# A change to a kernel

A Trainium2 kernel in Tile. Each change is traced through the code before it is run; then its result is given, and at the end why.

## The inputs

From the reference program:

~~~python
D_MODEL = 1024
BATCH = 1
SEQ = 1024
DEPTH = 1
CTX_LEN = 256
GRID_W = 64
D_MIX = D_MODEL
W_A = D_MIX // 4
W_B = D_MIX // 4
W_C = D_MIX // 4
W_D = D_MIX - W_A - W_B - W_C
MLSTM_HEADS = 4
MLSTM_HD = W_A // MLSTM_HEADS
MLSTM_CHUNK = 64
SGU_GROUPS = 4
SGU_GD = W_B // SGU_GROUPS
SGU_CHUNK = 128
CONV_WIDTH = 31
CONV_PAD = CONV_WIDTH // 2
S5_P = 16
S5_GROUPS = W_D // S5_P
S5_N = 64
D_FF = -(-8 * D_MODEL // (3 * 256)) * 256
ALPHA = (2 * DEPTH) ** 0.25
BETA = (8 * DEPTH) ** -0.25
LN_EPS = 1e-5
OFF_B = 4 * W_A + 4 * MLSTM_HEADS
OFF_C = OFF_B + 2 * W_B
OFF_D = OFF_C + 2 * W_C
P_IN = OFF_D + W_D
kernel_name = 'hybrid_parallel_mlstm_sgu_conv_s5_dit'
_first_inputs = setup_inputs
_narrow_inputs = setup_inputs
~~~

The reference program's inputs, by name, type and shape:

~~~text
x: float32 [1, 1024, 1024]
c: float32 [1, 1024]
ctx: float32 [1, 256, 1024]
c_ctx: float32 [1024]
w_mod: float32 [1, 1024, 6144]
b_mod: float32 [1, 6144]
w_in: float32 [1, 1024, 2320]
mlstm_gate_bias: float32 [1, 16]
mlstm_norm_w: float32 [1, 256]
sgu_ln_w: float32 [1, 256]
sgu_ln_b: float32 [1, 256]
sgu_w: float32 [1, 4, 128, 128]
sgu_b: float32 [1, 4, 128]
conv_w: float32 [1, 31, 256]
conv_b: float32 [1, 256]
conv_ln_w: float32 [1, 256]
conv_ln_b: float32 [1, 256]
s5_a_re: float32 [1, 2, 16, 64]
s5_a_im: float32 [1, 2, 16, 64]
s5_log_dt: float32 [1, 2, 16]
s5_b_re: float32 [1, 16, 64, 16]
s5_b_im: float32 [1, 16, 64, 16]
s5_c_re: float32 [1, 16, 16, 64]
s5_c_im: float32 [1, 16, 16, 64]
s5_d: float32 [1, 256]
s5_glu_w: float32 [1, 256, 256]
s5_glu_b: float32 [1, 256]
w_out: float32 [1, 1024, 1024]
ln1_w: float32 [1, 1024]
ln1_b: float32 [1, 1024]
w_ffn_in: float32 [1, 1024, 5632]
w_ffn_out: float32 [1, 2816, 1024]
ln2_w: float32 [1, 1024]
ln2_b: float32 [1, 1024]
~~~

## The kernel

This version passes the check below. Parts that the changes do not touch are left out, as marked.

~~~python
import math
from contextlib import ExitStack
import numpy as np
import concourse.bass as bass
import concourse.tile as tile
from concourse import mybir
F32 = mybir.dt.float32
F32R = mybir.dt.float32r
I32 = mybir.dt.int32
AF = mybir.ActivationFunctionType
ALU = mybir.AluOpType
MUL, ADD, SUB, MAX, MIN = ALU.mult, ALU.add, ALU.subtract, ALU.max, ALU.min
MAGIC = 12582912.0
def bc(ap, shape):
    return ap.to_broadcast(shape)
class Env:
    pass
class Slices:
    def __init__(self, t):
        self.t, self.o = t, 0
    def __call__(self, shape, rows=128):
# ... lines 22 to 27 left out
        if len(shape) == 2:
            x = x.rearrange("p (a b) -> p a b", b=shape[1])
        elif len(shape) == 3:
            x = x.rearrange("p (a b c) -> p a b c", b=shape[1], c=shape[2])
        return x
def exp_acc(e, x, shape, cut):
    v = e.nc.vector
    xs, n, r, p, o = (cut(shape) for _ in range(5))
    b = cut(shape).bitcast(I32)
    v.tensor_scalar(xs, x, -100.0, 100.0, op0=MAX, op1=MIN)
    v.tensor_scalar(n, xs, 1.4426950408889634, MAGIC, op0=MUL, op1=ADD)
    v.tensor_scalar(n, n, MAGIC, None, op0=SUB)
# ... lines 40 to 42 left out
    for k in (720, 120, 24, 6, 2, 1):
        v.scalar_tensor_tensor(p, p, 1.0 / k, r, op0=ADD, op1=MUL)
    v.tensor_scalar(n, n, -127.0, 128.0, op0=MAX, op1=MIN)
    v.tensor_scalar(b, n, 127.0, 8388608.0, op0=ADD, op1=MUL)
    s = b.bitcast(F32)
    v.scalar_tensor_tensor(o, p, 1.0, s, op0=ADD, op1=MUL)
    return o, p, s
def s5_pre(e, pool, a_re, a_im, log_dt, b_re, b_im, c_re, c_im, d_skip):
# ... lines 51 to 82 stand in the diff
    def t16(n, keep=False):
        return pool.tile(C16, F32, name=n) if keep else cut([16])
    rd, th, k, ph = t16("s5rd"), t16("s5th"), t16("s5k"), t16("s5ph")
    v.tensor_tensor(rd, re, dt, op=MUL)
    v.tensor_tensor(th, im, dt, op=MUL)
    inv = 1.0 / (2 * math.pi)
    v.tensor_scalar(k, th, inv, MAGIC, op0=MUL, op1=ADD)
    v.tensor_scalar(k, k, MAGIC, None, op0=SUB)
# ... lines 91 to 93 left out
    v.scalar_tensor_tensor(ph, k, -C1, th, op0=MUL, op1=ADD)
# ... lines 95 to 97 left out
    hi, lo = t16("s5hi"), t16("s5lo")
    v.tensor_scalar(hi, ph, 3072.0, 3072.0, op0=ADD, op1=SUB)
    v.tensor_tensor(lo, ph, hi, op=SUB)
    S.hi8, S.lo8 = t16("s5hi8", True), t16("s5lo8", True)
    f8 = t16("s5f8")
    v.tensor_scalar(f8, ph, 8.0, None, op0=MUL)
    v.tensor_scalar(k, f8, MAGIC, MAGIC, op0=ADD, op1=SUB)
    v.tensor_tensor(f8, f8, k, op=SUB)
    v.tensor_scalar(S.hi8, f8, 3072.0, 3072.0, op0=ADD, op1=SUB)
    v.tensor_tensor(S.lo8, f8, S.hi8, op=SUB)
    PS = [128, 16, 9]
    lidx = bc(e.jrow[:, None, 0:9], PS)
    lx, f, n, q1, s1, s2 = (cut([16, 9]) for _ in range(6))
# ... lines 111 to 117 left out
    a.activation(s1, f, AF.Sin, scale=math.pi)
    a.activation(s2, f, AF.Sin, scale=math.pi / 2)
    S.pr, S.pi = pool.tile(PS, F32, name="s5pr"), pool.tile(PS, F32, name="s5pi")
    v.tensor_tensor(q1, s1, s1, op=MUL)
    v.tensor_tensor(n, s2, s2, op=MUL)
    v.tensor_scalar(n, n, -2.0, 1.0, op0=MUL, op1=ADD)
    v.scalar_tensor_tensor(n, s1, 2.0, n, op0=MUL, op1=MUL)
    v.tensor_tensor(S.pi, n, mag, op=MUL)
    v.tensor_scalar(n, q1, -2.0, 1.0, op0=MUL, op1=ADD)
    v.tensor_tensor(S.pr, n, mag, op=MUL)
    S.r8 = t16("s5r8", True)
# ... lines 129 to 145 left out
    v.tensor_tensor(ci, ci, t, op=SUB)
    v.tensor_tensor(ci, ci, dn, op=MUL)
    S.Bb = pool.tile([128, 2, 2, 8, 16], F32, name="s5Bb")
    BS = [128, 8, 16]
    tb = Slices(e.tmp([128, 128], "hs"))([8, 16])
    for d in range(2):
        crd, cid = bc(cr[:, d * 8:d * 8 + 8, None], BS), bc(ci[:, d * 8:d * 8 + 8, None], BS)
        v.tensor_tensor(S.Bb[:, d, 0], Bt[:, 0], crd, op=MUL)
        v.tensor_tensor(tb, Bt[:, 1], cid, op=MUL)
        v.tensor_tensor(S.Bb[:, d, 0], S.Bb[:, d, 0], tb, op=SUB)
# ... lines 156 to 162 stand in the diff
NP = 2
def s5_unit_tables(e, S, u, tp, wp):
    nc = e.nc
    v, a, pe = nc.vector, nc.scalar, nc.tensor
    P0 = u * NP
    WT = tp.tile([128, NP, 2, 2, 128], F32, name="s5W")
    V = tp.tile([128, 2, 2, NP, 9, 16], F32, name="s5V", bufs=2)
    WS = [128, NP, 8, 16]
    VS = [128, NP, 9, 16]
    for d in range(2):
        dp = slice(d * 8 + P0, d * 8 + P0 + NP)
        pr, pi = S.pr[:, dp, :], S.pi[:, dp, :]
# ... lines 175 to 178 left out
        prw, piw = bc(prw[:, :, :, None], WS), bc(piw[:, :, :, None], WS)
        Br, Bi = (bc(S.Bb[:, d, i, P0:P0 + NP, None, :], WS) for i in range(2))
        wr, wi, t1 = (wp.tile(WS, F32, name=f"s5t{x}", tag=f"s5t{x}") for x in "abc")
        v.tensor_tensor(wr, prw, Br, op=MUL)
        v.tensor_tensor(t1, piw, Bi, op=MUL)
        v.tensor_tensor(wr, wr, t1, op=SUB)
        v.tensor_tensor(wi, prw, Bi, op=MUL)
        t2 = wp.tile(WS, F32, name="s5tc", tag="s5tc")
        v.tensor_tensor(t2, piw, Br, op=MUL)
        v.tensor_tensor(wi, wi, t2, op=ADD)
        for pp in range(NP // 2):
            ps = e.ps_ax()
            for x in range(2):
                for ri, w in enumerate((wr, wi)):
                    pe.transpose(ps[:, (x * 2 + ri) * 128:(x * 2 + ri + 1) * 128],
                                 w[:, pp * 2 + x].rearrange("n s p -> n (s p)"), e.ident)
            a.copy(WT[:, pp * 2:pp * 2 + 2, d], ps.rearrange("p (x r n) -> p x r n", x=2, r=2))
        if d == 1:
            pr, pi = pr[:, :, 8::-1], pi[:, :, 8::-1]
        pr, pi = bc(pr[:, :, :, None], VS), bc(pi[:, :, :, None], VS)
        Cr, Ci = (bc(S.CT[:, i, P0:P0 + NP, None, :], VS) for i in range(2))
        t1, t2 = (wp.tile(VS, F32, name=f"s5t{x}", tag=f"s5t{x}") for x in "ab")
        v.tensor_tensor(t1, pr, Cr, op=MUL)
        v.tensor_tensor(t2, pi, Ci, op=MUL)
        v.tensor_tensor(V[:, d, 0], t1, t2, op=SUB)
        t1, t2 = (wp.tile(VS, F32, name=f"s5t{x}", tag=f"s5t{x}") for x in "ab")
        v.tensor_tensor(t1, pi, Cr, op=MUL)
# ... lines 206 to 217 stand in the diff
            P = pp * 2 + x
            for d in range(2):
                for ri in range(2):
                    pe.matmul(ps[0:32, (x * 2 + d) * 128:(x * 2 + d + 1) * 128],
                              lhsT=BD[:, d * 2 + ri, P, :],
                              rhs=V[:, d, ri, P, d:d + 8].rearrange("n l q -> n (l q)"),
                              start=(ri == 0), stop=(ri == 1))
        pv = ps[0:32].rearrange("p (x d l q) -> p x d l q", x=2, d=2, q=16)
        P2 = slice(pp * 2, pp * 2 + 2)
        a.copy(TT[:, P2, 7:15], pv[:, :, 0])
        a.copy(TT[:, P2, 0:7], pv[:, :, 1, 0:7])
        v.tensor_tensor(TT[:, P2, 7], TT[:, P2, 7], pv[:, :, 1, 7], op=ADD)
        v.tensor_tensor(TT[:, P2, 7], TT[:, P2, 7], S.dd[:, P0 + pp * 2:P0 + pp * 2 + 2], op=ADD)
    dr = e.dram.tile([32, NP, 240], F32, name="s5dr")
    e.dma(dr, TT.rearrange("p P l q -> p P (l q)"))
    M = tp.tile([128, NP, 2, 128], F32, name="s5M", bufs=2)
    for s in range(8):
        for gi in range(2):
            e.dma(M[s * 16:(s + 1) * 16, :, gi, :], dr[gi * 16:(gi + 1) * 16, :, (7 - s) * 16:(7 - s) * 16 + 128])
    Ec, Es = (tp.tile([128, 2, NP, 160], F32, name=f"s5E{x}") for x in "cs")
    for d in range(2):
        f, n = Es[:, d], wp.tile([128, NP, 160], F32, name="s5ta", tag="s5ta")
        for P in range(NP):
# ... lines 241 to 243 left out
        for P in range(NP):
# ... lines 245 to 247 left out
        a.activation(n, f, AF.Sin, scale=math.pi / 2)
        a.activation(f, f, AF.Sin, scale=math.pi)
# ... lines 250 to 252 left out
        a.activation(n, n, AF.Copy, scale=-4.0, bias=2.0)
# ... lines 254 to 262 left out
    for P in range(NP):
# ... lines 264 to 295 left out
        for gi in range(2):
# ... lines 297 to 305 left out
    for gi in range(2):
# ... lines 307 to 309 left out
def s5_out(e, Yg, y0, yT, gw, gb, wp):
# ... lines 311 to 318 left out
    for m in range(2):
        for half in range(2):
# ... lines 321 to 324 left out
            sg = e.tmp([128, 512], "hs")
# ... lines 326 to 347 left out
def mlstm_gates(e, Gk, page, kp):
    nc = e.nc
    v, a, pe = nc.vector, nc.scalar, nc.tensor
    G = Env()
    N = 104
# ... lines 353 to 359 left out
    ps = e.ps_ax()
# ... lines 361 to 369 left out
    I, F = IF[0:N, 0], IF[0:N, 1]
    t, b, av, A, lf = (cut([128], N) for _ in range(5))
    a.activation(t, F, AF.Abs)
    a.activation(t, t, AF.Exp, scale=-1.0)
# ... lines 374 to 376 left out
    v.tensor_tensor(av, I, b, op=SUB)
# ... lines 378 to 381 left out
    ps = e.ps_ax()
# ... lines 383 to 385 left out
    be, gm, m, mp, em = (rr[:, i] for i in range(5))
# ... lines 387 to 389 left out
    v.tensor_tensor(mp, be, rst, op=ADD)
    v.tensor_tensor_scan(m, mp, gm, NEG, op0=ADD, op1=MAX)
    v.tensor_tensor(mp[:, 1:N], m[:, 0:N - 1], rst[:, 1:N], op=ADD)
    v.memset(mp[:, 0:1], NEG)
    v.tensor_tensor(em, be, m, op=SUB)
    dr = t[0:1, 0:N]
    v.tensor_tensor(dr, em, mp, op=ADD)
    a.activation(dr, dr, AF.Exp)
    ps = e.ps_ax()
    pe.matmul(ps[0:N, 0:1], lhsT=em, rhs=e.one[0:1, 0:1], start=True, stop=True)
    pe.matmul(ps[0:N, 1:2], lhsT=mp, rhs=e.one[0:1, 0:1], start=True, stop=True)
    col = cut([2], N)
    v.tensor_copy(col, ps[0:N, 0:2])
    ps = e.ps_ax()
# ... lines 404 to 413 left out
    hl = kp.tile([128, 4, 128], F32R, name="mhl", tag="mD", bufs=2)
    hi, lo, nh, nl = (hl[0:N, i] for i in range(4))
    v.tensor_copy(hi, av)
    v.tensor_tensor(lo, av, hi.bitcast(F32), op=SUB)
# ... lines 418 to 420 left out
    for d in range(2):
# ... lines 422 to 430 left out
        for x, (s1, s2) in enumerate(((hi, nh), (lo, nl))):
            o = slice(x * 64, x * 64 + 40)
            v.tensor_copy(R(AL[o]), s1[q].bitcast(F32))
            src = s2[q].bitcast(F32)
            src = src if d == 0 else src[:, ::-1]
# ... lines 436 to 438 left out
    ps = e.ps_ax()
# ... lines 440 to 462 left out
        ps = bank()
# ... lines 464 to 474 left out
        ps = bank()
# ... lines 476 to 485 left out
def mlstm_chunk(e, G, c, qT, kT, vx, hb, wp):
# ... lines 487 to 489 left out
    S = [e.ps_ax() for _ in range(2)]
# ... lines 491 to 494 left out
    tmp = wp.tile([128, 2, 4, 65], F32, name="mtmp")
    I = [e.ps_ax() for _ in range(2)]
# ... lines 497 to 501 left out
    for d in range(2):
        i = 2 + c if d == 0 else 9 - c
        wi = G.TW[:, 1, d].rearrange("p (r h c) -> p r h c", r=2, h=2)
# ... lines 505 to 507 left out
    for d in range(2):
        i = 2 + c if d == 0 else 9 - c
        ps = e.ps_ax()
        m = e.mask[:, d, None, :]
        pe.matmul(ps, lhsT=e.identr, rhs=bc(m, [128, 4, 128]), start=True, stop=False)
        pe.matmul(ps, lhsT=bc(e.sel1[0:104, i:i + 1], [104, 128]), rhs=G.R[d][0:104].rearrange("p h t -> p (h t)"),
                  start=False, stop=False)
        pe.matmul(ps, lhsT=G.AL[d][0:104], rhs=bc(e.sel2[0:104, i * 4:i * 4 + 4, None], [104, 4, 128]),
                  start=False, stop=True)
        D = wp.tile([128, 4, 128], F32, name="mD", tag="mD", bufs=2)
        a.activation(D.rearrange("p h t -> p (h t)"), ps, AF.Exp)
        for hh in range(2):
            P = D[:, hh * 2:hh * 2 + 2]
            v.tensor_tensor(P, S[hh][:, 0:256].rearrange("p (r t) -> p r t", r=2), P, op=MUL)
        ps = e.ps_ax()
# ... lines 523 to 538 left out
def mlstm_norm(e, hb, sq, c0, nw, sig, yT, wp, NC=4):
# ... lines 540 to 554 left out
        ps = e.ps_ax()
# ... lines 556 to 561 left out
    ps = e.ps_ax()
# ... lines 563 to 565 left out
    ps = e.ps_ax()
# ... lines 567 to 572 left out
def ln_stats(e, srcs, wp, tag, n):
    v = e.nc.vector
    st = wp.tile([128, len(srcs), 6], F32, name=f"{tag}st")
# ... lines 576 to 591 left out
        ps = e.ps_ax()
# ... lines 593 to 602 left out
def conv_taps(e, ap, j, wc, bcol, acc):
    v = e.nc.vector
    v.tensor_scalar(acc, ap[:, :, 0:64], wc[:, j, 0:1], bcol[:, j:j + 1], op0=MUL, op1=ADD)
    for k in range(1, 31):
        v.scalar_tensor_tensor(acc, ap[:, :, k:k + 64], wc[:, j, k:k + 1], acc, op0=MUL, op1=ADD)
def conv_norm(e, y, q, lnw, lnb, wp):
    v, a, pe = e.nc.vector, e.nc.scalar, e.nc.tensor
    ps = e.ps_ax()
# ... lines 611 to 614 left out
    xn = e.tmp([128, 2, 256], "hs")
    for i in range(2):
        v.tensor_scalar(xn[:, i], ps[:, i * 256:(i + 1) * 256], mv[:, i, 0:1], mv[:, i, 1:2], op0=SUB, op1=MUL)
    ps = e.ps_ax()
# ... lines 619 to 621 left out
    for j in range(2):
        a.activation(y[:, j, q * 256:(q + 1) * 256], ps[:, j * 256:(j + 1) * 256], AF.Silu,
                     scale=lnw[:, j:j + 1], bias=lnb[:, j:j + 1])
D = 1024
DFF = 2816
NFF = DFF // 128
ALPHA = 2.0 ** 0.25
PASSES = ((0, 0), (0, 1), (1, 0))
CST = (("ident", 128), ("jrow", 160), ("dl16", 16), ("dl4", 4), ("rst", 104),
       ("sel1", 10), ("sel2", 40), ("maskf", 128), ("maskb", 128))
def const_table():
    c = mlstm_consts()
    c["ident"] = np.eye(128, dtype=np.float32)
    c["jrow"] = np.tile(np.arange(160, dtype=np.float32), (128, 1))
    c["dl16"] = np.tile(np.eye(16, dtype=np.float32), (8, 1))
    return np.ascontiguousarray(np.concatenate([c[n] for n, _ in CST], 1))
def body(tc, A, out):
    nc = tc.nc
    v, a, pe, gp = nc.vector, nc.scalar, nc.tensor, nc.gpsimd
    e = Env()
    e.nc, e.tc = nc, tc
    st = ExitStack()
    with st:
        cp = st.enter_context(tc.tile_pool(name="const", bufs=1))
        pg = st.enter_context(tc.tile_pool(name="pages", bufs=10))
        sg = st.enter_context(tc.tile_pool(name="stage", bufs=2))
        mmp = st.enter_context(tc.tile_pool(name="mm", bufs=3, space=bass.MemoryType.PSUM))
        axp = st.enter_context(tc.tile_pool(name="ax", bufs=5, space=bass.MemoryType.PSUM))
        e.dram = st.enter_context(tc.tile_pool(name="dram", bufs=2, space=bass.MemoryType.DRAM))
# ... lines 651 to 657 stand in the diff
                return gp.dma_start(o, i, allow_slow_non_contiguous=True)
            return gp.dma_start(o, i)
        e.dma = e_dma
        ccol = cp.tile([128, 16], F32, name="ccol")
        crow = cp.tile([16, 128], F32, name="crow")
        ld(crow[0:8], A["c"].rearrange("o (k p) -> (o k) p", p=128))
        ld(crow[8:16], A["c_ctx"].rearrange("(k p) -> k p", p=128))
        cst = cp.tile([128, sum(n for _, n in CST)], F32, name="cst")
        ld(cst, A["cst"])
        off, o = {}, 0
        for n, w in CST:
            off[n] = slice(o, o + w)
            o += w
        e.ident, e.jrow, e.dl16, e.dl4, e.rst = (cst[:, off[n]] for n in ("ident", "jrow", "dl16", "dl4", "rst"))
        oz = cp.tile([128, 2], F32, name="oz")
# ... lines 673 to 683 stand in the diff
        a.activation(ccol, ps[:, 0:16], AF.Silu)
        col, o = {}, 0
        for n, src, k0, nk in vec:
            nc.scalar.dma_start(vrow[o:o + nk], A[src].rearrange("o (k p) -> (o k) p", p=128)[k0:k0 + nk])
# ... lines 688 to 695 stand in the diff
        s5 = tc.alloc_tile_pool(name="s5", bufs=1)
        S = s5_pre(e, s5, *[A["s5_" + n] for n in ("a_re", "a_im", "log_dt", "b_re", "b_im", "c_re", "c_im", "d")])
        modc = cp.tile([128, 16, 2], F32, name="modc")
        mc = modc.rearrange("p (a j) s -> p a j s", a=2)
        b1 = col["b1"].rearrange("p (a j) -> p a j", a=2)
        def mod_cols(cg):
            pm = [e.ps_ax() for _ in range(2)]
            for kk in range(4):
                w = page([128, 2, 2, 512])
                for i in range(2):
                    k = kk * 2 + i
                    ld(w[:, i], wm[k * 128:(k + 1) * 128, 0:2 * D].rearrange("p (a c) -> p a c", a=2)[:, :, cg * 512:(cg + 1) * 512])
                for i in range(2):
                    k = kk * 2 + i
                    for j in range(2):
                        pe.matmul(pm[j][0:2], lhsT=cs[:, k, :], rhs=w[:, i, j], start=(k == 0), stop=(k == 7))
            ps = e.ps_ax()
            for j in range(2):
                mrow = e.tmp([128, 512], "hs")
                (a.copy if j else v.tensor_copy)(mrow[0:2], pm[j][0:2])
                for x in range(4):
                    pe.transpose(ps[:, (j * 4 + x) * 2:(j * 4 + x) * 2 + 2], mrow[0:2, x * 128:(x + 1) * 128], e.ident[0:2, 0:2])
            o = mc[:, :, cg * 4:(cg + 1) * 4]
            pv = ps[:, 0:16].rearrange("p (a x s) -> p a x s", a=2, s=2)
            for j in range(2):
                v.scalar_tensor_tensor(o[:, j], pv[:, j], float(j), bc(b1[:, j, cg * 4:(cg + 1) * 4, None], [128, 4, 2]),
# ... lines 722 to 728 stand in the diff
        mod_cols(0)
        cx = mx.tile([128, 2, D], F32, name="vx", tag="vx")
        ld(cx, A["ctx"][0].rearrange("(i p) d -> p i d", p=128))
        xs = []
        for i in range(4):
            if i == 1:
                mod_cols(1)
            x = page([128, 2, D]) if i else mx.tile([128, 2, D], F32, name="ap", tag="ap")
            ld(x, A["x"][0, i * 256:(i + 1) * 256].rearrange("(i p) d -> p i d", p=128))
            xs.append(x)
        hc = [page([128, 8, 256], F32R) for _ in range(2)]
        H = [[[None, None], [None, None]] for _ in range(2)]
        def hc_tile(k):
            ps = e.ps_ax()
            for i in range(2):
                pe.transpose(ps[:, i * 128:(i + 1) * 128], cx[:, i, k * 128:(k + 1) * 128], e.ident)
            split_mod(ps[:, 0:256], modc[:, 8 + k, 1:2], modc[:, k, 1:2], hc[0][:, k], hc[1][:, k])
        def h_tile(half, k):
            if k % 4 == 0:
                for hl in range(2):
                    H[hl][half][k // 4] = page([128, 4, 512], F32R)
            ps = e.ps_ax()
            for i in range(4):
                pe.transpose(ps[:, i * 128:(i + 1) * 128], xs[half * 2 + i // 2][:, i % 2, k * 128:(k + 1) * 128], e.ident)
            split_mod(ps, modc[:, 8 + k, 0:1], modc[:, k, 0:1], H[0][half][k // 4][:, k % 4], H[1][half][k // 4][:, k % 4])
# ... lines 754 to 756 left out
        for half in range(2):
            for k in range(8):
                h_tile(half, k)
        T0 = s5_unit_tables(e, S, 0, s5, s5)
        def wtile(srcs, nk, width, scale=None, pool_tag=None):
            raw = sg.tile([128, nk, width], F32, name="raw", tag="raw")
            o = 0
            for s in srcs:
                w = s.shape[-1]
                ld(raw[:, :, o:o + w], s.rearrange("(k p) w -> p k w", p=128))
                o += w
            hl = pool_tag([128, 2, nk, width], F32R) if pool_tag else \
                sg.tile([128, 2, nk, width], F32R, name="whl", tag="whl")
            if scale is not None:
                v.tensor_tensor(raw, raw, scale, op=MUL)
            with tc.high_priority():
                a.copy(hl[:, 0], raw)
# ... lines 774 to 785 stand in the diff
                        pe.matmul(cpt[:, 0:256], lhsT=W[:, wi, k, :], rhs=cps[hi][:, k, :], **f)
            return ps, cpt
        def projK(Ws, lhs, ps):
            for k in range(8):
                for n, (wi, hi) in enumerate(PASSES):
                    pe.matmul(ps, lhsT=lhs(hi, k), rhs=Ws[k // 4][:, wi, k % 4, :],
                              start=(k == 0 and n == 0), stop=(k == 7 and n == 2))
        lat = lambda t: (lambda hi, k: H[hi][t // 4][k // 4][:, k % 4, (t % 4) * 128:(t % 4 + 1) * 128])
        ctxl = lambda t: (lambda hi, k: hc[hi][:, k, t * 128:(t + 1) * 128])
        y = {}
        kxc = cp.tile([128, 2, 256], F32, name="kxc")
        vxc = cp.tile([128, 2, 4, 65], F32, name="vxc")
        Gk = cp.tile([128, 10, 16], F32, name="Gk")
        gbias = cp.tile([128, 16], F32, name="gbias")
        gp.dma_start(gbias, A["mlstm_gate_bias"].to_broadcast([128, 16]))
        kw = lambda kh: slice(kh * 512, kh * 512 + 512)
        def wvg():
            return [wtile([win[kw(kh), 512:768], win[kw(kh), 1024:1040]], 4, 272) for kh in range(2)]
        def evac_vg(ps, vdst, j):
            a.copy(vdst[:, :, 0:64], ps[:, 0:256].rearrange("p (h x) -> p h x", h=4))
            gp_ones(vdst)
# ... lines 807 to 830 stand in the diff
            projK(Wk, ctxl(j), ps[:, 0:256])
            a.activation(kxc[:, j], ps[:, 0:256], AF.Copy, scale=0.125)
        Wv = wvg()
        for j in range(2):
            ps = ps_mm()
# ... lines 836 to 841 stand in the diff
            zs = s5.tile([128, 8, 160], F32, name="s5zs", tag=("s5Yg", "s5V")[b], bufs=b + 1)
            ps, cps = projT(W, (0, 1), H, hc)
            a.copy(zs[:, :, 0:32], cps[:, 0:256].rearrange("p (c s) -> p s c", s=8))
            for h in range(2):
                a.copy(zs[:, :, 32 + h * 64:96 + h * 64], ps[h].rearrange("p (c s) -> p s c", s=8))
            gp.dma_start(zd[b], zs.rearrange("p s c -> p (s c)"))
            Ub = s5.tile([128, 8, 160], F32, name="s5U", bufs=2)
            zv = zd[b].rearrange("(g p) (s c) -> s p g c", g=8, s=8)
            for s in range(8):
                gp.dma_start(Ub[s * 16:(s + 1) * 16], zv[s])
            U.append(Ub)
        Ug = lambda g: U[g // 8][:, g % 8, :]
        Yg = s5.tile([128, 8, 256], F32, name="s5Yg", tag="s5Yg")
        NU = 8 // NP
        T = T0
        for u in range(NU):
# ... lines 858 to 864 stand in the diff
        s5.release()
        ap = mx.tile([128, 2, 16, 94], F32, name="ap", tag="ap")
        gp.memset(ap, 0.0)
        for j in range(2):
            ps, _ = projT(wtile([win[:, 1552 + j * 128:1552 + (j + 1) * 128]], 8, 128), (0, 1), H)
            for h in range(2):
                a.copy(ap[:, j, h * 8:h * 8 + 8, 15:79], ps[h].rearrange("p (r t) -> p r t", t=64))
# ... lines 872 to 880 stand in the diff
            ps = ps_mm()
            projK(Wv, lat(j), ps[:, 0:272])
            evac_vg(ps, vx[:, j], 2 + j)
        def latT(o, n0, func, **kw_):
            for b in range(2):
                ps, _ = projT(wtile([win[:, n0 + b * 128:n0 + (b + 1) * 128]], 8, 128), (0, 1), H)
                for h in range(2):
                    a.activation(o[:, b, h * 512:(h + 1) * 512], ps[h], func, **kw_)
            return o
        kT = latT(page([128, 2, 1024]), 256, AF.Copy, scale=0.125)
        pg2 = st.enter_context(tc.tile_pool(name="pages2", bufs=4, reuse_waits="tile"))
        page2 = lambda shape, dt=F32: pg2.tile(shape, dt, name="pg2", tag="pg2")
        mp = tc.alloc_tile_pool(name="mixers", bufs=1, side="right", reuse_waits="tile")
        cr = mp.tile([128, 434], F32R, name="cr")
        v.tensor_copy(cr[:, 0:128], e.ident)
# ... lines 896 to 908 stand in the diff
        qT = latT(page2([128, 2, 1024]), 0, AF.Copy)
        y["b"] = latT(page2([128, 2, 1024]), 1040, AF.Gelu_apprx_tanh)
        gv = page2([128, 8, 256])
        Wb = [wtile([win[kw(kh), 1296:1552]], 4, 256) for kh in range(2)]
        for j2 in range(4):
            ps = ps_mm()
            for i in range(2):
# ... lines 916 to 923 stand in the diff
        wsT, B = sgu_consts(e, wsl, col["glb"], bsb, mp.tile([128, 4, 128], F32, name="gw"), mp.tile([128, 2, 128], F32, name="gb"))
# ... lines 925 to 931 stand in the diff
                if c % 2 == 0:
                    hb = mp.tile([128, 2, 4, 64], F32, name="mhb")
# ... lines 934 to 970 stand in the diff
            v.tensor_scalar(mv[:, 1:2], mv[:, 1:2], 1e-5, None, op0=ADD)
            a.activation(mv[:, 1:2], mv[:, 1:2], AF.Sqrt)
            v.reciprocal(mv[:, 1:2], mv[:, 1:2])
            v.tensor_scalar(mv[:, 0:1], mv[:, 0:1], mv[:, 1:2], -1.0, op0=MUL, op1=MUL)
# ... lines 975 to 1026 stand in the diff
                    v.tensor_tensor(XN[t][:, i], XN[t][:, i], ab[:, 1], op=ADD)
            parts = [range(0, 4), range(4, 8), range(8, 12), range(12, 16), range(16, 19), range(19, 22)]
            def w2tile(part, cq, pool_tag=None):
                n = len(part)
                cs_ = slice(cq * 256, (cq + 1) * 256)
                return wtile([w2[part[0] * 128:(part[0] + n) * 128, cs_]], n, 256,
                             scale=bc(g2[:, None, cs_], [128, n, 256]), pool_tag=pool_tag)
# ... lines 1034 to 1040 stand in the diff
                        s = e.tmp([128, 512], "hs")
                        a.activation(s, pg_[h], AF.Silu)
                        sl.append(s)
                    pu, _ = projT(wtile([w1[:, DFF + f * 128:DFF + (f + 1) * 128]], 8, 128), (0, 1), H2, mm=e.ps_ax)
                    for h in range(2):
                        t_ = slice(h * 512, (h + 1) * 512)
                        v.tensor_tensor(sl[h], pu[h], sl[h], op=MUL)
                        a.copy(g[:, 0, t_], sl[h])
                        v.tensor_tensor(g[:, 1, t_], sl[h], g[:, 0, t_].bitcast(F32), op=SUB)
                    gT.append(g)
                n = len(part)
                def mm2(ps, W, t):
                    for fi in range(n):
                        for m, (wi, hi) in enumerate(PASSES):
                            pe.matmul(ps, lhsT=gT[fi][:, hi, t * 128:(t + 1) * 128], rhs=W[:, wi, fi, :],
                                      start=(fi == 0 and m == 0), stop=(fi == n - 1 and m == 2))
                if pi < len(parts) - 1:
                    for cq in range(4):
                        W = w2tile(part, cq)
                        for t2 in range(4):
                            ps = e.ps_ax().rearrange("p (i x) -> p i x", i=2)
                            for i in range(2):
                                mm2(ps[:, i], W, t2 * 2 + i)
                            y_ = XN[t2][:, :, cq * 256:(cq + 1) * 256]
# ... lines 1065 to 1071 stand in the diff
                        r = XN[t // 2][:, t % 2]
                        st6 = sg.tile([128, 2, 6], F32, name="l1s", tag="l1s")
                        for c in range(2):
                            ps = e.ps_ax()
                            for q in range(2):
                                mm2(ps[:, q * 256:(q + 1) * 256], Ws[c * 2 + q], t)
                            cs_ = slice(c * 512, (c + 1) * 512)
                            v.tensor_tensor(r[:, cs_], r[:, cs_], ps, op=ADD)
                            v.bn_stats(st6[:, c], r[:, cs_])
                        layer_norm(r, st6, r)
                        v.tensor_tensor(r, r, l2[:, 0], op=MUL)
                        v.tensor_tensor(r, r, l2[:, 1], op=ADD)
                        ld(out[0, t * 128:(t + 1) * 128, :], r)
_INS = ['x', 'c', 'ctx', 'c_ctx', 'w_mod', 'b_mod', 'w_in', 'mlstm_gate_bias', 'mlstm_norm_w',
        'sgu_ln_w', 'sgu_ln_b', 'sgu_w', 'sgu_b', 'conv_w', 'conv_b', 'conv_ln_w', 'conv_ln_b',
        's5_a_re', 's5_a_im', 's5_log_dt', 's5_b_re', 's5_b_im', 's5_c_re', 's5_c_im', 's5_d',
        's5_glu_w', 's5_glu_b', 'w_out', 'ln1_w', 'ln1_b', 'w_ffn_in', 'w_ffn_out', 'ln2_w', 'ln2_b']
_OUTS = [((1, 1024, 1024), 'float32')]
def kernel(**inputs):
# ... lines 1091 to 1099 left out
    shape, dtype = _OUTS[0]
# ... lines 1101 to 1105 left out
~~~

## The check

Each version is built for the chip and then run in the instruction-level simulator with its race detector on. The run must end, and the outputs must be finite and agree with the reference within bounds. A version can fail by a data race, a semaphore race, a deadlock, NaN or inf, wrong values, a read of memory that it has not written, or a refusal by the build. The simulator fills memory that was never written with NaN and refuses most reads of bytes that still belong to an earlier tile. Tile gives a tile its slot at its first write; tiles of one tag take their slots in the order in which the code first writes them, while other ready work may be reordered; a deadlock over slots is found when the kernel is built.

## Change 1, to the kernel above

~~~diff
--- before.py
+++ after.py
@@ -51,32 +51,38 @@
     nc = e.nc
     v, a, pe = nc.vector, nc.scalar, nc.tensor
     S = Env()
-    rows = e.tmp([128, 3, 128], "hs")
+    rows = e.tmp([16, 4, 128], "hs")
     ld = pool.tile([16, 2], F32, name="s5ld")
-    crow = e.tmp([128, 2, 128], "hs")
-    Bt = pool.tile([128, 2, 8, 16], F32, name="s5Bt")
-    dsk = pool.tile([32, 8], F32, name="s5dsk")
-    e.dma(rows[0:16, 0, :], a_re.rearrange("o d (P i) n -> (o d P) (i n)", i=2))
-    e.dma(rows[0:16, 1, :], a_im.rearrange("o d (P i) n -> (o d P) (i n)", i=2))
-    e.dma(ld, log_dt.rearrange("o d (P i) -> (o d P) i", i=2))
+    crow = e.tmp([128, 2, 2, 64], "hs")
+    Bt = pool.tile([128, 2, 8, 16], F32, name="s5Bt", tag="s5BD")
+    q = nc.scalar.dma_start
+    q(rows[:, 0], a_re.rearrange("o d (P i) n -> (o d P) (i n)", i=2))
+    q(rows[:, 1], a_im.rearrange("o d (P i) n -> (o d P) (i n)", i=2))
+    q(ld, log_dt.rearrange("o d (P i) -> (o d P) i", i=2))
+    q(rows[0:8, 3, 0:32], d_skip.rearrange("o (P x) -> (o P) x", x=32))
+    for i, x in enumerate((b_re, b_im)):
+        q(Bt[:, i], x.rearrange("o (P i) n p -> (i n) (o P) p", i=2))
     for i, x in enumerate((c_re, c_im)):
-        for P in range(8):
-            e.dma(crow[P * 16:(P + 1) * 16, i, :].rearrange("q (i n) -> q i n", i=2),
-                  x[0, 2 * P:2 * P + 2].rearrange("i q n -> q i n"))
-    for i, x in enumerate((b_re, b_im)):
-        e.dma(Bt[:, i], x.rearrange("o (P i) n p -> (i n) (o P) p", i=2))
-    e.dma(dsk, d_skip.rearrange("o (P x) -> x (o P)", x=32), slow=True)
-    v.tensor_copy(rows[0:16, 2, :].rearrange("p (i n) -> p i n", i=2), bc(ld[:, :, None], [16, 2, 64]))
+        q(crow[:, i], x.rearrange("o (h g) q n -> (g q) (o h) n", h=2))
+    v.tensor_copy(rows[:, 2].rearrange("p (i n) -> p i n", i=2), bc(ld[:, :, None], [16, 2, 64]))
     ps = e.ps_ax()
     for i in range(3):
-        pe.transpose(ps[:, i * 16:(i + 1) * 16], rows[0:16, i, :], e.ident[0:16, 0:16])
-    for i in range(2):
-        pe.transpose(ps[:, 64 + i * 128:64 + (i + 1) * 128], crow[:, i, :], e.ident)
+        pe.transpose(ps[:, i * 16:(i + 1) * 16], rows[:, i], e.ident[0:16, 0:16])
+    pe.transpose(ps[0:32, 48:56], rows[0:8, 3, 0:32], e.ident[0:8, 0:8])
+    pc = e.ps_ax()
+    eye = e.ident.rearrange("p (P i q) -> p i P q", i=2, q=16)
+    for gi in range(2):
+        for ri in range(2):
+            for h in range(2):
+                pe.matmul(pc[gi * 64:(gi + 1) * 64, (ri * 2 + h) * 64:(ri * 2 + h + 1) * 64], lhsT=crow[:, ri, h, :],
+                          rhs=eye[:, gi], start=True, stop=True)
     cut = Slices(pool.tile([128, 2080], F32, name="s5Yg", tag="s5Yg"))
     lam = cut([3, 16])
     CT = pool.tile([128, 2, 8, 16], F32, name="s5CT")
     v.tensor_copy(lam, ps[:, 0:48].rearrange("p (a b) -> p a b", a=3))
-    v.tensor_copy(CT, ps[:, 64:320].rearrange("p (a b c) -> p a b c", a=2, b=8))
+    dsk = pool.tile([32, 8], F32, name="s5dsk")
+    v.tensor_copy(CT, pc[:, 0:256].rearrange("p (a b c) -> p a b c", a=2, b=8))
+    v.tensor_copy(dsk, ps[0:32, 48:56])
     re, im = lam[:, 0, :], lam[:, 1, :]
     dt, _, _ = exp_acc(e, lam[:, 2, :], [16], cut)
     C16 = [128, 16]
@@ -156,7 +162,7 @@
         v.tensor_tensor(S.Bb[:, d, 1], Bt[:, 0], cid, op=MUL)
         v.tensor_tensor(tb, Bt[:, 1], crd, op=MUL)
         v.tensor_tensor(S.Bb[:, d, 1], S.Bb[:, d, 1], tb, op=ADD)
-    S.CT, S.Bt = CT, Bt
+    S.CT = CT
     S.dd = pool.tile([32, 8, 16], F32, name="s5dd")
     v.tensor_tensor(S.dd, bc(dsk[:, :, None], [32, 8, 16]), bc(e.dl16[0:32, None, :], [32, 8, 16]), op=MUL)
     return S
@@ -206,12 +212,12 @@
         v.tensor_tensor(t2, pr, Ci, op=MUL)
         v.scalar_tensor_tensor(V[:, d, 1].rearrange("n P l q -> n (P l q)"), t1.rearrange("n P l q -> n (P l q)"),
                                -1.0, t2.rearrange("n P l q -> n (P l q)"), op0=MUL, op1=SUB)
-    BD = wp.tile([128, 4, NP, 32], F32, name="s5BD")
+    BD = wp.tile([128, 4, NP, 32], F32, name="s5BD", tag="s5BD")
     nc.gpsimd.memset(BD, 0.0)
     Bf = S.Bb.rearrange("n d r P p -> n (d r) P p")[:, :, P0:P0 + NP]
     v.tensor_copy(BD[0:64, :, :, 0:16], Bf[0:64])
     v.tensor_copy(BD[64:128, :, :, 16:32], Bf[64:128])
-    TT = wp.tile([32, NP, 15, 16], F32, name="s5TT")
+    TT = wp.tile([32, NP, 15, 16], F32, name="s5TT", tag="s5TT")
     for pp in range(NP // 2):
         ps = e.ps_ax()
         for x in range(2):
@@ -651,7 +657,7 @@
         e.ps_ax = lambda: axp.tile([128, 512], F32, name="ax", tag="ax")
         ps_mm = lambda: mmp.tile([128, 512], F32, name="mm", tag="mm")
         page = lambda shape, dt=F32: pg.tile(shape, dt, name="pg", tag="pg")
-        e.tmp = lambda shape, n: sg.tile(shape, F32, name=n, tag=n)
+        e.tmp = lambda shape, n: sg.tile(shape, F32, name=n, tag=n, bufs=3 if n == "hs" else 2)
         ld = nc.sync.dma_start
         def e_dma(o, i, slow=False):
             if slow:
@@ -673,11 +679,11 @@
         v.memset(oz[:, 0:1], 1.0)
         v.memset(oz[:, 1:2], 0.0)
         e.one, e.zero = oz[:, 0:1], oz[:, 1:2]
-        vec = (("b1", "b_mod", 0, 16), ("b2", "b_mod", 24, 16), ("mnw", "mlstm_norm_w", 0, 2), ("glw", "sgu_ln_w", 0, 2),
+        vec = (("b1", "b_mod", 0, 16), ("b2", "b_mod", 16, 24), ("mnw", "mlstm_norm_w", 0, 2), ("glw", "sgu_ln_w", 0, 2),
                ("glb", "sgu_ln_b", 0, 2), ("cb", "conv_b", 0, 2), ("clw", "conv_ln_w", 0, 2), ("clb", "conv_ln_b", 0, 2),
                ("gb", "s5_glu_b", 0, 2), ("l1w", "ln1_w", 0, 8), ("l1b", "ln1_b", 0, 8))
-        vrow = cp.tile([64, 128], F32, name="vrow")
-        vcol = cp.tile([128, 64], F32, name="vcol")
+        vrow = cp.tile([72, 128], F32, name="vrow")
+        vcol = cp.tile([128, 72], F32, name="vcol")
         gp.memset(vrow, 0.0)
         ps = e.ps_ax()
         pe.transpose(ps[:, 0:16], crow, e.ident[0:16, 0:16])
@@ -688,8 +694,8 @@
             col[n] = vcol[:, o:o + nk]
             o += nk
         ps = e.ps_ax()
-        pe.transpose(ps[:, 0:64], vrow, e.ident[0:64, 0:64])
-        a.copy(vcol, ps[:, 0:64])
+        pe.transpose(ps[:, 0:72], vrow, e.ident[0:72, 0:72])
+        a.copy(vcol, ps[:, 0:72])
         cs = ccol.rearrange("p (s k) -> p k s", s=2)
         wm = A["w_mod"][0]
         mx = tc.alloc_tile_pool(name="mx", bufs=1, side="right")
@@ -722,7 +728,7 @@
                                        op0=ADD, op1=ADD)
         def split_mod(src, s, b, hi, lo):
             n = src.shape[-1]
-            t = sg.tile([128, 512], F32, name="hs", tag="hs")
+            t = e.tmp([128, 512], "hs")
             a.activation(hi, src, AF.Identity, scale=s, bias=b)
             a.activation(t[:, 0:n], src, AF.Identity, scale=s, bias=b)
             v.tensor_tensor(lo, t[:, 0:n], hi.bitcast(F32), op=SUB)
@@ -774,12 +780,12 @@
                 v.tensor_tensor(hl[:, 1], raw, hl[:, 0].bitcast(F32), op=SUB)
             return hl
         win = A["w_in"][0]
-        def projT(W, halves, Hx, cps=None, mm=None):
+        def projT(W, halves, Hx, cps=None, mm=None, ks=range(8)):
             ps = {h: (mm or ps_mm)() for h in halves}
             cpt = ps_mm() if cps is not None else None
-            for k in range(8):
+            for i, k in enumerate(ks):
                 for n, (wi, hi) in enumerate(PASSES):
-                    f = dict(start=(k == 0 and n == 0), stop=(k == 7 and n == 2))
+                    f = dict(start=(i == 0 and n == 0), stop=(i == 7 and n == 2))
                     for h in halves:
                         pe.matmul(ps[h], lhsT=W[:, wi, k, :], rhs=Hx[hi][h][k // 4][:, k % 4, :], **f)
                     if cps is not None:
@@ -807,24 +813,24 @@
             v.tensor_tensor(Gk[:, j], ps[:, 256:272], gbias, op=ADD)
         def gp_ones(vdst):
             gp.memset(vdst[:, :, 64:65], 1.0)
-        def mod_acc(acc, s, with_b):
-            gp.memset(acc, 0.0)
-            if with_b:
-                gp.dma_start(acc[0:1], A["b_mod"][:, s * D:(s + 1) * D])
+        def mod_acc(acc, wt, c0):
+            n = acc.shape[-1]
             for k in range(8):
-                w = e.tmp([128, D], "raw")
-                ld(w, wm[k * 128:(k + 1) * 128, s * D:(s + 1) * D])
-                v.scalar_tensor_tensor(acc, w, ccol[:, k:k + 1], acc, op0=MUL, op1=ADD)
-            return acc
-        def mod_row(s):
-            row = cp.tile([128, D], F32, name="grow")
-            mod_acc(row, s, True)
-            pss = [e.ps_ax() for _ in range(2)]
-            for j in range(2):
-                pe.matmul(pss[j], lhsT=bc(e.one, [128, 128]), rhs=row[:, j * 512:(j + 1) * 512], start=True, stop=True)
-            for j in range(2):
-                a.copy(row[:, j * 512:(j + 1) * 512], pss[j])
-            return row
+                w = wt()
+                ld(w, wm[k * 128:(k + 1) * 128, c0:c0 + n])
+                if k:
+                    v.scalar_tensor_tensor(acc, w, ccol[:, k:k + 1], acc, op0=MUL, op1=ADD)
+                else:
+                    v.tensor_scalar(acc, w, ccol[:, k:k + 1], None, op0=MUL)
+        m2c = cp.tile([128, 24], F32, name="m2c")
+        def mod_late(pool):
+            for i in range(6):
+                acc = pool.tile([128, 512], F32, name="macc")
+                mod_acc(acc, lambda: pool.tile([128, 512], F32, name="mw", bufs=2), (4 + i) * 512)
+                ps = e.ps_ax()
+                for j in range(4):
+                    pe.matmul(ps[:, j:j + 1], lhsT=acc[:, j * 128:(j + 1) * 128], rhs=e.one, start=True, stop=True)
+                v.tensor_tensor(m2c[:, i * 4:i * 4 + 4], ps[:, 0:4], col["b2"][:, i * 4:i * 4 + 4], op=ADD)
         Wk = [wtile([win[kw(kh), 256:512]], 4, 256) for kh in range(2)]
         for j in range(2):
             ps = ps_mm()
@@ -836,6 +842,7 @@
             projK(Wv, ctxl(j), ps[:, 0:272])
             evac_vg(ps, vxc[:, j], j)
         U = []
+        mod_late(s5)
         zd = e.dram.tile([2, 128, 1280], F32, name="zd")
         for b in range(2):
             W = wtile([win[:, 2064 + b * 128:2064 + (b + 1) * 128]], 8, 128)
@@ -858,7 +865,7 @@
             s5_unit(e, S, T, u, Ug, Yg, s5)
             if u < NU - 1:
                 T = s5_unit_tables(e, S, u + 1, s5, s5)
-        gw = s5.tile([128, 2, 256], F32, name="s5gw")
+        gw = s5.tile([128, 2, 256], F32, name="s5gw", tag="s5TT")
         gp.dma_start(gw, A["s5_glu_w"][0].rearrange("(k p) m -> p k m", p=128))
         y["d"] = page([128, 2, 1024])
         s5_out(e, Yg, [s5.tile([128, 1024], F32, name="s5U", bufs=2) for _ in range(2)], y["d"], gw, col["gb"], s5)
@@ -872,9 +879,17 @@
             ps, _ = projT(wtile([win[:, 1808 + j * 128:1808 + (j + 1) * 128]], 8, 128), (0, 1), H)
             for h in range(2):
                 th = e.tmp([128, 512], "hs").rearrange("p (r t) -> p r t", t=64)
-                a.activation(th, ps[h].rearrange("p (r t) -> p r t", t=64), AF.Tanh, scale=0.5)
                 w_ = ap[:, j, h * 8:h * 8 + 8, 15:79]
-                v.scalar_tensor_tensor(w_, th, 1.0, w_, op0=ADD, op1=MUL)
+                with tc.high_priority():
+                    a.activation(th, ps[h].rearrange("p (r t) -> p r t", t=64), AF.Tanh, scale=0.5)
+                    v.scalar_tensor_tensor(w_, th, 1.0, w_, op0=ADD, op1=MUL)
+        wcr = e.tmp([31, 256], "hs")
+        wc = mx.tile([128, 2, 31], F32, name="wc")
+        gp.dma_start(wcr, A["conv_w"][0])
+        ps = e.ps_ax()
+        for j in range(2):
+            pe.transpose(ps[:, j * 31:(j + 1) * 31], wcr[:, j * 128:(j + 1) * 128], e.ident[0:31, 0:31])
+        v.tensor_scalar(wc, ps[:, 0:62].rearrange("p (j k) -> p j k", j=2), 0.5, None, op0=MUL)
         vx = mx.tile([128, 8, 4, 65], F32, name="vx", tag="vx")
         Wv = wvg()
         for j in range(8):
@@ -896,13 +911,6 @@
         v.tensor_copy(cr[:, 128:434], cst[:, off["sel1"].start:off["maskb"].stop])
         e.identr, e.sel1, e.sel2 = cr[:, 0:128], cr[:, 128:138], cr[:, 138:178]
         e.mask = cr[:, 178:434].rearrange("p (d t) -> p d t", d=2)
-        wcr = mp.tile([31, 256], F32, name="wcr")
-        wc = mp.tile([128, 2, 31], F32, name="wc")
-        gp.dma_start(wcr, A["conv_w"][0])
-        ps = e.ps_ax()
-        for j in range(2):
-            pe.transpose(ps[:, j * 31:(j + 1) * 31], wcr[:, j * 128:(j + 1) * 128], e.ident[0:31, 0:31])
-        v.tensor_scalar(wc, ps[:, 0:62].rearrange("p (j k) -> p j k", j=2), 0.5, None, op0=MUL)
         G = mlstm_gates(e, Gk, page2([128, 2048]), mp)
         C = mp.tile([128, 8, 2, 2, 65], F32, name="mC")
         mlstm_states(e, G, kxc, vxc, kT, vx, C, mp)
@@ -916,8 +924,8 @@
                 projK(Wb, lat(j2 * 2 + i), ps[:, i * 256:(i + 1) * 256])
             a.activation(gv[:, j2 * 2:j2 * 2 + 2].rearrange("p i x -> p (i x)"), ps, AF.Gelu_apprx_tanh)
         y["a"] = latT(page2([128, 2, 1024]), 768, AF.Sigmoid)
-        wsl = e.tmp([128, 4, 128], "hs")
-        bsb = e.tmp([128, 2, 128], "hs")
+        wsl = mp.tile([128, 4, 128], F32, name="gwl")
+        bsb = mp.tile([128, 2, 128], F32, name="gbs")
         gp.dma_start(wsl, A["sgu_w"][0].rearrange("g t s -> t g s"))
         for g in range(4):
             gp.dma_start(bsb[(g % 2) * 64:(g % 2) * 64 + 64, g // 2, :], A["sgu_b"][0, g:g + 1, :].to_broadcast([64, 128]))
@@ -925,7 +933,7 @@
         for hf in range(2):
             sgu_norm(e, gv, hf * 4, mp)
             sgu_mix(e, gv, hf, wsT, B, col["glw"], y["b"])
-        y["c"] = page2([128, 2, 1024])
+        y["c"] = ap.rearrange("p j r t -> p j (r t)")[:, :, 0:D]
         hb = None
         for hf in range(2):
             for c in range(hf * 4, hf * 4 + 4):
@@ -934,37 +942,18 @@
                 mlstm_chunk(e, G, c, qT, kT, vx[:, c], hb[:, c % 2], mp)
                 if c % 2:
                     mlstm_norm(e, hb, e.tmp([128, 8, 64], "hs"), c - 1, col["mnw"], y["a"], y["a"], mp, NC=2)
-            rows = slice(hf * 8, hf * 8 + 8)
             for j in range(2):
-                conv_taps(e, ap[:, j, rows], j, wc, col["cb"], y["c"][:, j].rearrange("p (r t) -> p r t", t=64)[:, rows])
+                acc = e.tmp([128, 8, 64], "hs")
+                conv_taps(e, ap[:, j, hf * 8:hf * 8 + 8], j, wc, col["cb"], acc)
+                a.copy(y["c"][:, j, hf * 512:(hf + 1) * 512], acc.rearrange("p r t -> p (r t)"))
             for q in range(hf * 2, hf * 2 + 2):
                 conv_norm(e, y["c"], q, col["clw"], col["clb"], mp)
-        grow = mod_row(2)
-        WO = [[None] * 4 for _ in range(2)]
-        for kk in (3, 1, 0, 2):
-            WO[0][kk] = page([128, 2, D], F32R)
-            WO[1][kk] = page([128, 2, D], F32R)
-            for i in range(2):
-                raw = sg.tile([128, D], F32, name="raw", tag="raw")
-                ld(raw, A["w_out"][0, (kk * 2 + i) * 128:(kk * 2 + i + 1) * 128, :])
-                a.copy(WO[0][kk][:, i], raw)
-                v.tensor_tensor(WO[1][kk][:, i], raw, WO[0][kk][:, i].bitcast(F32), op=SUB)
         mp.release()
-        mx.release()
-        pg3 = st.enter_context(tc.tile_pool(name="pages3", bufs=6, side="right", reuse_waits="tile"))
-        page3 = lambda shape, dt=F32: pg3.tile(shape, dt, name="pg3", tag="pg3")
-        b2c, s2, b2 = (cp.tile([128, n], F32, name=f"b2{n}{i}") for i, n in enumerate((16, 8, 8)))
-        def late_mod():
-            for o, s in ((0, 3), (8, 4)):
-                acc = mod_acc(page3([128, D]), s, False)
-                ps = e.ps_ax()
-                for j in range(8):
-                    pe.matmul(ps[:, j:j + 1], lhsT=acc[:, j * 128:(j + 1) * 128], rhs=e.one, start=True, stop=True)
-                v.tensor_tensor(b2c[:, o:o + 8], ps[:, 0:8], col["b2"][:, o:o + 8], op=ADD)
-            v.tensor_scalar(b2c[:, 8:16], b2c[:, 8:16], 1.0, None, op0=ADD)
-            v.tensor_tensor(s2, col["l1w"], b2c[:, 8:16], op=MUL)
-            v.tensor_tensor(b2, col["l1b"], b2c[:, 8:16], op=MUL)
-            v.tensor_tensor(b2, b2, b2c[:, 0:8], op=ADD)
+        s2, b2 = (cp.tile([128, 8], F32, name=n) for n in ("s2", "b2"))
+        g1, sh2, sc2 = (m2c[:, i * 8:(i + 1) * 8] for i in range(3))
+        v.scalar_tensor_tensor(s2, sc2, 1.0, col["l1w"], op0=ADD, op1=MUL)
+        v.scalar_tensor_tensor(b2, sc2, 1.0, col["l1b"], op0=ADD, op1=MUL)
+        v.tensor_tensor(b2, b2, sh2, op=ADD)
         def layer_norm(r, st6, dst):
             mv = sg.tile([128, 2], F32, name="l1m", tag="l1m")
             v.bn_aggr(mv, st6.rearrange("p a b -> p (a b)"))
@@ -975,52 +964,67 @@
             a.activation(dst, r, AF.Identity, scale=mv[:, 1:2], bias=mv[:, 0:1])
         XN = []
         H2 = [[[None, None], [None, None]] for _ in range(2)]
-        ko = {"a": 0, "b": 2, "c": 4, "d": 6}
-        for t in range(8):
-            half = t // 4
-            if t % 2 == 0:
-                XN.append((page2, page3, page3, page)[t // 2]([128, 2, D]))
-            xn = XN[t // 2][:, t % 2]
-            xr = sg.tile([128, D], F32, name="raw", tag="raw")
-            ld(xr, A["x"][0, t * 128:(t + 1) * 128, :])
-            yh = sg.tile([128, 2, 8, 128], F32R, name="whl", tag="whl")
-            for n in "dbac":
-                src = y[n][:, :, t * 128:(t + 1) * 128]
-                hi, lo = (yh[:, hl, ko[n]:ko[n] + 2] for hl in range(2))
-                a.copy(hi, src)
-                v.tensor_tensor(lo, src, hi.bitcast(F32), op=SUB)
-            st6 = sg.tile([128, 2, 6], F32, name="l1s", tag="l1s")
-            ps = [ps_mm() for _ in range(2)]
-            for n, k in enumerate((6, 7, 2, 3, 0, 1, 4, 5)):
-                for m, (wi, hi) in enumerate(PASSES):
-                    for c in range(2):
-                        pe.matmul(ps[c], lhsT=yh[:, hi, k], rhs=WO[wi][k // 2][:, k % 2, c * 512:(c + 1) * 512],
-                                  start=(n == 0 and m == 0), stop=(n == 7 and m == 2))
-            for c in range(2):
-                cs_ = slice(c * 512, (c + 1) * 512)
-                v.tensor_tensor(xn[:, cs_], ps[c], grow[:, cs_], op=MUL)
-                v.scalar_tensor_tensor(xn[:, cs_], xr[:, cs_], ALPHA, xn[:, cs_], op0=MUL, op1=ADD)
-                v.bn_stats(st6[:, c], xn[:, cs_])
-            layer_norm(xn, st6, xn)
-            if t % 4 == 3:
-                if half == 0:
-                    late_mod()
-                for k in range(8):
-                    if k % 4 == 0:
-                        for hl in range(2):
-                            H2[hl][half][k // 4] = (page if half else page3)([128, 4, 512], F32R)
-                    ps = e.ps_ax()
-                    for i in range(4):
-                        tt = half * 4 + i
-                        pe.transpose(ps[:, i * 128:(i + 1) * 128], XN[tt // 2][:, tt % 2, k * 128:(k + 1) * 128], e.ident)
-                    split_mod(ps, s2[:, k:k + 1], b2[:, k:k + 1], H2[0][half][k // 4][:, k % 4], H2[1][half][k // 4][:, k % 4])
+        page3 = None
+        wo = A["w_out"][0]
+        for half in range(2):
+            Y = [[[None, None], [None, None]] for _ in range(2)]
+            for kk in (1, 0):
+                for hl in range(2):
+                    Y[hl][half][kk] = page([128, 4, 512], F32R)
+                for n, i0 in ((("d", 2), ("c", 0)) if kk else (("b", 2), ("a", 0))):
+                    src = y[n][:, :, half * 512:(half + 1) * 512]
+                    hi, lo = (Y[hl][half][kk][:, i0:i0 + 2] for hl in range(2))
+                    a.copy(hi, src)
+                    v.tensor_tensor(lo, src, hi.bitcast(F32), op=SUB)
+            if half:
+                mx.release()
+                pg3 = st.enter_context(tc.tile_pool(name="pages3", bufs=6, side="right", reuse_waits="tile"))
+                page3 = lambda shape, dt=F32: pg3.tile(shape, dt, name="pg3", tag="pg3")
+            for i in range(2):
+                XN.append((page2, page, page2, page2)[half * 2 + i]([128, 2, D]))
+                ld(XN[-1], A["x"][0, half * 512 + i * 256:half * 512 + (i + 1) * 256].rearrange("(i p) d -> p i d", p=128))
+            for j in range(8):
+                ps, _ = projT(wtile([wo[:, j * 128:(j + 1) * 128]], 8, 128), (half,), Y, ks=(6, 7, 2, 3, 4, 5, 0, 1))
+                t_ = e.tmp([128, 512], "hs")
+                a.activation(t_, ps[half], AF.Identity, scale=g1[:, j:j + 1])
+                pt = e.ps_ax()
+                for i in range(4):
+                    pe.transpose(pt[:, i * 128:(i + 1) * 128], t_[:, i * 128:(i + 1) * 128], e.ident)
+                for i in range(2):
+                    x_ = XN[half * 2 + i][:, :, j * 128:(j + 1) * 128]
+                    v.scalar_tensor_tensor(x_, x_, ALPHA, pt[:, i * 256:(i + 1) * 256].rearrange("p (i c) -> p i c", i=2),
+                                           op0=MUL, op1=ADD)
+            for t in range(half * 4, half * 4 + 4):
+                xn = XN[t // 2][:, t % 2]
+                st6 = sg.tile([128, 2, 6], F32, name="l1s", tag="l1s")
+                for c in range(2):
+                    v.bn_stats(st6[:, c], xn[:, c * 512:(c + 1) * 512])
+                layer_norm(xn, st6, xn)
+            for k in range(8):
+                if k % 4 == 0:
+                    for hl in range(2):
+                        H2[hl][half][k // 4] = (page3 if page3 else page)([128, 4, 512], F32R)
+                ps = e.ps_ax()
+                for i in range(4):
+                    tt = half * 4 + i
+                    pe.transpose(ps[:, i * 128:(i + 1) * 128], XN[tt // 2][:, tt % 2, k * 128:(k + 1) * 128], e.ident)
+                split_mod(ps, s2[:, k:k + 1], b2[:, k:k + 1], H2[0][half][k // 4][:, k % 4], H2[1][half][k // 4][:, k % 4])
         w1, w2 = A["w_ffn_in"][0], A["w_ffn_out"][0]
         if True:
             ab = page2([128, 2, D])
             ld(ab[:, 0], A["ln1_w"].to_broadcast([128, D]))
             ld(ab[:, 1], A["ln1_b"].to_broadcast([128, D]))
             v.tensor_scalar(ab, ab, ALPHA, None, op0=MUL)
-            g2 = mod_row(5)
+            g2 = page3([128, D])
+            mod_acc(g2, lambda: e.tmp([128, D], "raw"), 5 * D)
+            brow = e.tmp([1, D], "raw")
+            ld(brow, A["b_mod"][:, 5 * D:6 * D])
+            v.tensor_tensor(g2[0:1], g2[0:1], brow, op=ADD)
+            pss = [e.ps_ax() for _ in range(2)]
+            for j in range(2):
+                pe.matmul(pss[j], lhsT=bc(e.one, [128, 128]), rhs=g2[:, j * 512:(j + 1) * 512], start=True, stop=True)
+            for j in range(2):
+                a.copy(g2[:, j * 512:(j + 1) * 512], pss[j])
             for t in range(4):
                 for i in range(2):
                     v.tensor_tensor(XN[t][:, i], XN[t][:, i], ab[:, 0], op=MUL)
@@ -1034,7 +1038,7 @@
             for pi, part in enumerate(parts):
                 gT = []
                 for f in part:
-                    g = (page2 if f % 8 > 4 else page)([128, 2, 1024], F32R)
+                    g = (page, page, page, page, page, page2, page3)[f % 7]([128, 2, 1024], F32R)
                     pg_, _ = projT(wtile([w1[:, f * 128:(f + 1) * 128]], 8, 128), (0, 1), H2)
                     sl = []
                     for h in range(2):
@@ -1065,7 +1069,7 @@
                             v.tensor_tensor(y_, y_, ps, op=ADD)
                 else:
                     Ws = [w2tile(part, cq, page) for cq in range(4)]
-                    l2 = page([128, 2, D])
+                    l2 = page3([128, 2, D])
                     ld(l2[:, 0], A["ln2_w"].to_broadcast([128, D]))
                     ld(l2[:, 1], A["ln2_b"].to_broadcast([128, D]))
                     for t in range(8):
~~~

### Trace

1. Hunks in order.
- `s5_pre` loads: `rows` becomes [16,4,128], `crow` [128,2,2,64]; `Bt` joins tag `s5BD`; loads move to the scalar queue; `CT` comes from eight matmuls into `pc`; `dsk` comes from a transpose into `ps[0:32,48:56]`.
- `S.Bt` is dropped; `BD` and `TT` get explicit tags.
- `e.tmp`: tag `hs` gets 3 slots, others 2.
- `vec`: `b2` covers `b_mod` rows 16 to 39; `vrow` and `vcol` grow to 72, and so does the transpose.
- `split_mod` uses `e.tmp`; `projT` takes `ks`.
- `mod_acc` is rewritten; `mod_late(s5)` fills `m2c` through `macc` and `mw`.
- `gw` joins tag `s5TT`.
- The conv gate gets high priority; `wcr` moves to `hs`, `wc` to `mx`; `wsl` and `bsb` move to `mp`.
- `y["c"]` aliases `ap`; the taps go through an `hs` tile.
- The output projection is rewritten per half; `mx.release()` and `pages3` move into half 1.
- `g2`, `g` and `l2` change pools.

2. `CT`. In `crow`, partition g*16+q holds group h*8+g. `eye[:, gi]` selects partitions (P4*2+gi)*16+q into column (P4,q). Output partition gi*64+n, column ri*128+h*64+P4*16+q, holds group 2*(h*4+P4)+gi. This is the old layout with P = h*4+P4. Each matmul has `start=True, stop=True`, so nothing accumulates, and all 256 columns read are written on both partition halves. `dsk[x,P]` equals `d[P*32+x]`, and only `rows[0:8,3,0:32]` is read, which the DMA writes.

3. Tag sharing in `s5`. `Bt` is last read in the `S.Bb` loop, and `BD` is first written after `s5_pre` returns. `TT` is last read by the DMA to `dr` in unit 3, before `gw` is loaded. Whether anything still reads `S.Bt` lies in omitted lines.

4. `vec` sums to 16+24+14+16 = 70 rows. That disagrees with 72, but the old sum was 62 against 64, and `gp.memset(vrow, 0.0)` covers the two spare rows. `mod_late` runs i = 0..5 over columns 2048 to 5119, which are sections 2, 3, 4; `col["b2"]` column i*4+j is `b_mod` row 16+i*4+j, the same columns. So `g1`, `sh2`, `sc2` are gate, shift and scale. Trip k = 0 of `mod_acc` overwrites `acc`, which replaces the memset.

5. Does the alias of `y["c"]` on `ap` destroy conv input? Each j spans 16*94 = 1504 elements. For hf = 0 the taps read rows 0 to 7, elements 0 to 751, into `acc`; the copy then writes 0 to 511. For hf = 1 the taps read 752 to 1503, untouched so far; the copy writes 512 to 1023 after `acc` is complete. `conv_norm` for q = 0, 1 writes only below 512. The input is always consumed before it is overwritten.

6. Projection values. `Y[..][1]` holds c at 0:2 and d at 2:4 (k = 4 to 7); `Y[..][0]` holds a and b (k = 0 to 3), matching the old `ko`. `ks` is a permutation of 0 to 7, with start and stop on `i`. `ps[half]` has output features on partitions, so `g1[:, j:j+1]` is the right scale. Block i of `pt` is tokens i*128, and `XN[half*2+i]` takes blocks 2i and 2i+1. Each column block j is scaled by `ALPHA` once.

7. Slots of `pages` (10) in half 0. The input `H` tiles are dead after `y["a"] = latT(...)`, and `kT` after the last `mlstm_chunk`. `y["d"]` stays live until half 1 reads it. The count runs: `y["d"]` 1, four `Y` tiles 5, `XN[1]` 6. `page3` is still `None`, so `H2[.][0]` comes from `page`; the `Y` tiles are dead after j = 7, leaving 1+1+4 = 6.

8. Half 1 of `pages`. Four new `Y` tiles bring the count to 10, which just fits. `y["d"]` dies in kk = 1, and the `Y` tiles die after the projection. `H2[.][1]` goes to `page3`. Entering the FFN, `pages` holds `XN[1]` and four `H2` tiles, leaving 5 free.

9. Slots of `pages2` (4). Before the projection it holds `qT`, `y["b"]`, `gv`, `y["a"]`; the gate page has to be free by `y["a"]`, which reads unchanged. `XN[0]` takes a slot freed by `qT` or `gv`, and `XN[2]` the other. `XN[3]` waits for `y["a"]` or `y["b"]`, whose last reads are the half 1 splits, written earlier in the code and independent of `XN[3]`. Then `ab` takes the fourth slot and dies after the `XN` scaling loop, so one slot is free for `g`.

10. Slots of `pages3` (6). Four `H2` tiles and `g2` make 5; `g2` is read by every `w2tile`. One slot is free for `g` and `l2`.

11. FFN parts. f%7 = 5 goes to `page2` (f = 5, 12, 19), f%7 = 6 to `page3` (f = 6, 13, 20). Pages per part from `page`: 4, 2, 4, 2, 3, 1. Each part's tiles die at its `mm2`, which depends on no later part, so waiting for slots closes. In the last part f = 21 takes one page and `Ws` four: 5 of 5 free.

12. Can `l2 = page3(...)` get a slot? `g` for f = 20 holds the sixth slot until the last `mm2` at t = 7, and `l2` is read at t = 0. But the four `H2` tiles die after the projections of f = 21, and `g2` after the fourth `w2tile`; none of these waits on `l2`. In the code the loads of `l2` follow the `Ws` raw loads, and none of those releases needs them. The suspicion closes there.

13. Tags in `stage`. `hs`: `sl` holds two of three; `wcr`, `acc` and `t_` are short-lived. `raw`: `brow` [1,D] is read once on partition 0, matching `g2[0:1]`. After half 0 `wtile` uses only `sg`.

14. Space. `hs` grows by one slot, 2 KiB if no omitted `hs` tile is larger than [128,512]. `s5` gains `macc` 2 KiB and `mw` 4 KiB, and loses `Bt` 1 KiB and `gw` 2 KiB less 128 bytes of `s5TT` growth. `const` loses `grow`, 4 KiB. `mp` gains 3 KiB and loses `wcr` 1 KiB. Net growth is about 1 KiB in the S5 phase and near zero in the mixer phase. With `pages3` open: 80+32+48 KiB of pages as before. The totals depend on omitted tiles and cannot be formed.

15. `mx.release()` follows the last reads of `y["c"]`, in half 1, kk = 1. `pages3` opens with `reuse_waits="tile"`, and its first write, `H2`, depends on the projection that consumed those reads.

16. No fault follows from the printed lines. The riskiest new access is the copy into `y["c"]` over `ap`, closed by `conv_taps(..., acc)` finishing before `a.copy` and by 512 < 752. The remaining risks are SBUF space and the slot counts that fit exactly. The forecast is a pass.

Verdict before the run: it passes the check (chance of passing: 66 in 100).

### Result

The version passed the check.

## Why change 1 passed

A near version deadlocked:

~~~text
DeadlockException: Deadlock detected!
Tile whl_8767 (needed by I-8769, InstTensorCopy from kernel.py::779) is waiting for a slot of tag 'whl' (without tag= or offset=, a tile's tag is its name) of pool 'stage' (bufs=2); all of that tag's slots are held by whl_8547, whl_8657.
Tile pg3_8424 (needed by I-8540, InstTensorCopy from kernel.py::1052) is waiting for a slot of tag 'pg3' (without tag= or offset=, a tile's tag is its name) of pool 'pages3' (bufs=6); all of that tag's slots are held by pg3_5159, pg3_5160, pg3_5197, pg3_5198, pg3_5239, pg3_8182.
[cut]
~~~

From that version to this one:

~~~diff
--- before.py
+++ after.py
@@ -1039,5 +1039,5 @@
                 gT = []
                 for f in part:
-                    g = (page, page3, page, page2, page, page, page3)[f % 7]([128, 2, 1024], F32R)
+                    g = (page, page, page, page, page, page2, page3)[f % 7]([128, 2, 1024], F32R)
                     pg_, _ = projT(wtile([w1[:, f * 128:(f + 1) * 128]], 8, 128), (0, 1), H2)
                     sl = []
@@ -1070,5 +1070,5 @@
                 else:
                     Ws = [w2tile(part, cq, page) for cq in range(4)]
-                    l2 = page([128, 2, D])
+                    l2 = page3([128, 2, D])
                     ld(l2[:, 0], A["ln2_w"].to_broadcast([128, D]))
                     ld(l2[:, 1], A["ln2_b"].to_broadcast([128, D]))
~~~

The tightest place is pool `pages3` (bufs=6) during the FFN. Four `H2` tiles and `g2` hold five slots until the last part, so one slot is left for `g`. The rule comes from the code: `mm2` reads every `gT[fi]` of a part, so all `g` tiles of a part are live together, and a part may take at most one from `page3`.

The line `g = (page, page, page, page, page, page2, page3)[f % 7]` keeps this. It sends f = 6, 13 and 20 to `page3`, each in a different part.

The near version's tuple also sent f % 7 = 1 there, that is f = 1, 8 and 15. Part `range(12, 16)` then needs both f = 13 and f = 15, seven live tiles for six slots. The message fits: five neighbouring ids pg3_5159 to pg3_5239 are likely `H2` and `g2`, pg3_8182 likely f = 13, and the waiting pg3_8424 likely f = 15. The wait of whl_8767 likely follows from it: two `w2tile` results fill tag `whl`, and their `mm2` needs the missing `g`. Tile found this while building, so no program came out. The pass is a simulator result; the chip is not run.

The trace in hindsight. The forecast was right. Steps 10 and 11 decided it: one free slot in `pages3`, with f = 6, 13, 20 in separate parts. The counts 4, 2, 4, 2, 3, 1 recount correctly. Step 13 is false in "After half 0 `wtile` uses only `sg`": `w2tile(part, cq, page)` puts four `hl` tiles in `pages`, which step 11 did count. Step 3 (readers of `S.Bt`), step 9 (release of the gate page) and step 14 (space totals) rested on left-out lines. The pass settles all three. Step 8 overstates the need with "10, which just fits": the loop runs kk = 1 first, and `y["d"]` has its last read there, before the two `Y` tiles of kk = 0 are written, so nine slots of `pages` suffice.

To carry over. When a loop spreads tiles over pools by a modulo index and a later step reads a whole group of them at once, list for each group how many tiles each pool receives. Compare that count with the pool's slots minus the tiles that stay live past the group.
